# A change to a kernel

A Trainium2 kernel in raw Bass. Each change is traced through the code before it is run; then its result is given, and at the end why.

## The inputs

From the reference program:

~~~python
D_MODEL = 2048
BATCH = 1
SEQ = 128
DEPTH = 1
DEC_BATCH = 1
DEC_SEQ = 512
PAST_LEN = 128
GRID_W = 64
RET_HEADS = 8
RET_DK = 128
RET_DV = 128
D_RET = RET_HEADS * RET_DV
HG_HEADS = 8
HG_DK = 128
HG_DV = 128
D_HG = HG_HEADS * HG_DV
D_MIX = D_RET + D_HG
N_IN_PARTS = 9
D_IN = N_IN_PARTS * 1024
CHUNK = 64
ROPE_BASE = 10000.0
EPS = 1e-6
kernel_name = 'bidir_retention_hgrn2_hybrid_step'
F32 = jnp.float32
_drawn_inputs = setup_inputs
def setup_inputs(seed: int = 0) -> dict:
    key = jax.random.key(seed)
    ks = jax.random.split(key, 20)
    nrm = jax.random.normal
    state_ret_shape = (DEC_BATCH, DEPTH, RET_HEADS, RET_DK, RET_DV)
    state_hg_shape = (DEC_BATCH, DEPTH, HG_HEADS, HG_DK, HG_DV)
    base_decay = jnp.log(2.0 ** (-5.0 - jnp.arange(RET_HEADS, dtype=F32)))
    return {
        'x_prompt': nrm(ks[0], (BATCH, SEQ, D_MODEL), F32),
        'x_sample': nrm(ks[1], (DEC_BATCH, DEC_SEQ, D_MODEL), F32),
        'state_ret_fwd': nrm(ks[2], state_ret_shape, F32),
        'state_ret_bwd': nrm(ks[3], state_ret_shape, F32),
        'state_hgrn_fwd': nrm(ks[4], state_hg_shape, F32),
        'state_hgrn_bwd': nrm(ks[5], state_hg_shape, F32),
        'c': nrm(ks[6], (DEC_BATCH, D_MODEL), F32),
        'c_ctx': nrm(ks[7], (D_MODEL,), F32),
        'norm_w': 1.0 + 0.02 * nrm(ks[8], (DEPTH, D_MODEL), F32),
        'w_ada': 0.5 * D_MODEL ** -0.5 * nrm(ks[9], (DEPTH, D_MODEL, 3 * D_MODEL), F32),
        'b_ada': 0.02 * nrm(ks[10], (DEPTH, 3 * D_MODEL), F32),
        'w_in': D_MODEL ** -0.5 * nrm(ks[11], (DEPTH, D_MODEL, D_IN), F32),
        'ret_decay': base_decay[None, None, :] + 0.1 * nrm(ks[12], (DEPTH, 2, RET_HEADS), F32),
        'hg_lower_bounds': 0.1 * nrm(ks[13], (2, DEPTH + 1, D_HG), F32),
        'hg_norm_w': 1.0 + 0.02 * nrm(ks[14], (DEPTH, HG_DV), F32),
        'w_out': D_MIX ** -0.5 * nrm(ks[15], (DEPTH, D_MIX, D_MODEL), F32),
        'final_norm_w': 1.0 + 0.02 * nrm(ks[16], (D_MODEL,), F32),
    }
def setup_inputs(seed=0):
    import zlib
    import numpy as np
    out = dict(_drawn_inputs(seed))
    spreads = {}
    factors = {'state_hgrn_fwd': 5.947, 'state_hgrn_bwd': 6.983, 'hg_norm_w': 8.0, 'final_norm_w': 2.905}
    for name, (base, spread) in spreads.items():
        noise = np.random.default_rng([zlib.crc32(name.encode()), seed]).standard_normal(out[name].shape)
        drawn = base * np.exp(spread * noise) if base else spread * noise
        out[name] = __import__('jax').numpy.asarray(drawn.astype(out[name].dtype))
    for name, factor in factors.items():
        out[name] = (out[name] * factor).astype(out[name].dtype)
    return out
~~~

## The kernel

This version passes the check below. Parts that the changes do not touch are left out, as marked.

~~~python
from contextlib import ExitStack
import concourse.bass as bass
from concourse import mybir
P = 128
D_MODEL = 2048
KT = D_MODEL // P
CTX, LAT = 128, 512
T = CTX + LAT
TILES = T // P
HALF = T // 2
HEADS = 8
PARTS = 9
HEAD_COLS = HEADS * P
CHUNKS = 2 * PARTS
KC = KT // 2
CHUNK_COLS = KC * P
WIDE = 512
WK = CHUNK_COLS // WIDE
WCHUNKS = KT // WK
# ... lines 20 to 32 left out
LEVELS = 7
PRODUCTS = LEVELS + 1
# ... lines 35 to 55 left out
def layer(nc, x_prompt, x_sample, s_ret_f, s_ret_b, s_hg_f, s_hg_b, c, c_ctx, norm_w, w_ada, b_ada,
# ... lines 57 to 59 left out
    with ctx:
        def sb(name, shape, dt=F32):
            return ctx.enter_context(nc.sbuf_tensor(name, shape, dt))
        class Signal:
            def __init__(self, name, each=1):
                self.sem, self.each = ctx.enter_context(nc.semaphore(name)), each
            def at(self, h, k=None):
                return self.each * h + (self.each if k is None else k)
        def due(signal, h, k=None):
            value = signal.at(h, k)
            return not isinstance(value, int) or value > 0
        con = sb("con", [P, NCONST])
        hT_hi = sb("hT_hi", [P, KT, T], F32R)
        hT_lo = sb("hT_lo", [P, KT, T], F32R)
        w_hi = sb("w_hi", [P, 2, CHUNK_COLS], F32R)
        w_lo = sb("w_lo", [P, 2, CHUNK_COLS], F32R)
        small = sb("small", [P, 448])
        AREA = 24320
# ... lines 78 to 84 stand in the diff
        rel = con[:, C_REL:C_REL + REL]
        reset = con[:, C_RESET:C_RESET + T]
# ... lines 87 to 89 left out
        def cols(n):
            used[0] += n
            assert used[0] <= AREA, used[0]
            return area[:, used[0] - n:used[0]]
# ... lines 94 to 99 left out
        RET0 = used[0]
        rq, rk, rvT = cols(T), cols(T), cols(T)
        rtok = cols(T).rearrange("p (t d) -> p t d", d=P)
        rsg = cols(T)
        strip = cols(REL)
        sT = cols(4 * LAT + P)
        rsq, rr = sT[:, 0:T], sT[:, 2 * LAT:2 * LAT + T]
        rope_q, rope_k = sT[:, 2 * LAT:3 * LAT], sT[:, 3 * LAT:4 * LAT]
        RET1 = used[0]
        rqd = cols(2 * LAT).rearrange("p (s n) -> p s n", s=2)
        graw = area[:, used[0] - 2 * LAT:used[0] - 2 * LAT + T]
# ... lines 111 to 114 left out
        hq = cols(T)
        F = cols(2 * T).rearrange("p (s n) -> p s n", s=2)
        K = cols(2 * T).rearrange("p (s n) -> p s n", s=2)
        B = cols(2 * T).rearrange("p (s n) -> p s n", s=2)
        KL = cols(2 * T).rearrange("p (s n) -> p s n", s=2)
        hsq, hr = KL[:, 0, :], KL[:, 1, :]
        kltok = cols(8 * P).rearrange("p (t d) -> p t d", d=P)
        XE = cols(4 * T).rearrange("p (b s n) -> p b s n", b=2, s=2)
        S = cols(8 * P).rearrange("p (s t d) -> p s t d", s=2, t=4)
        hst = cols(2 * P).rearrange("p (s n) -> p s n", s=2)
        htok = cols(T).rearrange("p (t d) -> p t d", d=P)
# ... lines 126 to 131 stand in the diff
        ada_raw = area[:, SLOT0:SLOT0 + ADA_SLOTS * D_MODEL].rearrange("p (s n) -> p s n", s=ADA_SLOTS)
        gate_raw = ada_raw[:, ADA_SLOTS - GATE_SLOTS:ADA_SLOTS, :]
        M0 = SLOT0 + ADA_SLOTS * D_MODEL
        gate_row = area[:, M0:M0 + WIDE]
        cs = area[:, M0 + WIDE:M0 + 2 * WIDE].rearrange("p (k m) -> p k m", k=KT)
        mod_row = area[:, M0 + 2 * WIDE:M0 + 3 * WIDE]
        vec_in = area[0:VECS, M0 + 3 * WIDE:M0 + 3 * WIDE + P]
        vecT = area[:, M0 + 3 * WIDE + P:M0 + 3 * WIDE + P + 3 * KT]
# ... lines 140 to 150 stand in the diff
        gated = rqd
        c_raw = sc(2 * KT).rearrange("p (w k) -> p w k", w=2)
# ... lines 153 to 187 left out
        landed = [Signal(f"landed{j}", 16 * CHUNKS // 3) for j in range(3)]
        wt_hi, wt_lo, wt_used = Signal("wt_hi", CHUNKS), Signal("wt_lo", CHUNKS), Signal("wt_used", CHUNKS)
# ... lines 190 to 194 left out
        r_tok = Signal("r_tok", 2)
        r_sT = Signal("r_sT", 5)
# ... lines 197 to 203 stand in the diff
        h_klx, h_eb, h_ekl = Signal("h_klx"), Signal("h_eb"), Signal("h_ekl")
        h_dec, h_qr, h_kl = Signal("h_dec"), Signal("h_qr"), Signal("h_kl")
        h_tok, h_kltok, h_state = Signal("h_tok"), Signal("h_kltok"), Signal("h_state")
        h_S = Signal("h_S", 3)
        xq, xa, xe = Signal("xq", LEVELS), Signal("xa", LEVELS), Signal("xe", LEVELS)
        lq, la = Signal("lq", LEVELS), Signal("la", PRODUCTS)
        h_sT = Signal("h_sT", PRODUCTS)
# ... lines 211 to 218 stand in the diff
        res_in = [Signal(f"res_in{nb}", 4 * 16) for nb in range(OUT_BLOCKS)]
        fnw_in, weighted = Signal("fnw_in", 16), Signal("weighted", (OUT_BLOCKS - 1) * TILES)
# ... lines 221 to 243 left out
        def ctx_scores(h, level):
            return ps[:, BB if h is not None or level == 0 else DD, 0:P]
        def ctx_sums(h):
            return ps[:, BB, 0:P] if h is not None else ps[:, DD, P:2 * P]
        def low_by(k):
            return k % 2
# ... lines 250 to 256 stand in the diff
            def load_ada(c):
                group, k = c // KT, c % KT
# ... lines 259 to 271 left out
            for t in range(TILES):
                src = x_prompt[0] if t == 0 else x_sample[0, (t - 1) * P:t * P, :]
                sp.dma_start(x_in[:, t, :], src).then_inc(x_landed[t].sem, 16)
# ... lines 275 to 278 left out
            sp.dma_start(vec_in[4 * HEADS:4 * HEADS + 2 * KT, :], b_ada[0, 0:2 * D_MODEL].rearrange("(r d) -> r d", d=P)).then_inc(vec_landed.sem, 16)
# ... lines 280 to 283 left out
            for g in range(4):
                sp.dma_start(gate_row[g * QUAD:g * QUAD + 2, :],
                             b_ada[0:1, 2 * D_MODEL + g * WIDE:2 * D_MODEL + (g + 1) * WIDE].broadcast_to([2, WIDE])).then_inc(g_bias.sem, 16)
            def load(h, n):
                if n < 3:
                    if not (isinstance(h, int) and h == 0):
                        if due(wt_lo, h - 1, CHUNKS + n - 2):
                            sp.wait_ge(wt_lo.sem, wt_lo.at(h - 1, CHUNKS + n - 2))
                else:
                    if due(wt_lo, h, n - 2):
                        sp.wait_ge(wt_lo.sem, wt_lo.at(h, n - 2))
# ... lines 295 to 298 left out
            def store_states(h, new_f, new_b, buf, ready, stored):
                sp.wait_ge(ready.sem, ready.at(h))
                for s, new in enumerate((new_f, new_b)):
                    sp.dma_start(new[0, 0, bass.ds(h, 1)].rearrange("h d v -> (h d) v"), buf[:, s, :]).then_inc(stored.sem, 16)
            def items(n, h, prev):
                if n == 2 and prev is None:
                    sp.dma_start(con[:, NSTART:NCONST], consts[:, NSTART:NCONST]).then_inc(con_in.sem, 16)
                if prev is None and n >= 1:
                    for k in gate_chunks(n - 1):
                        load_gate(k)
                if n == 14 and prev is None:
                    sp.wait_ge(gate_ready.sem, gate_ready.at(0))
                    for w in range(2):
                        sp.dma_start(gate_dram[w].rearrange("(g n) -> g n", g=4), gate_row[w:P:QUAD, :]).then_inc(gate_stored.sem, 16)
# ... lines 313 to 320 stand in the diff
                    for s, old in enumerate((s_ret_f, s_ret_b)):
                        sp.dma_start(rS0[:, s, :], old[0, 0, bass.ds(h, 1)].rearrange("h d v -> (h d) v")).then_inc(r_S0.sem, 16)
                if n == 8 and prev is not None:
                    store_states(prev, n_hg_f, n_hg_b, hst, h_state, h_state_stored)
                if n == 9 and h is not None:
                    sp.wait_ge(r_k.sem, r_k.at(h))
                    if prev is not None:
                        sp.wait_ge(r_stored.sem, r_stored.at(prev))
                    for src, dst in ((rq, rope_q), (rk, rope_k)):
                        for p in range(0, P, ROTARY):
# ... lines 331 to 338 stand in the diff
                    if prev is None:
                        sp.wait_ge(g_used.sem, g_used.at(KT - 1))
                    for s, old, at in ((0, s_hg_f, 0), (1, s_hg_b, 3)):
                        sp.dma_start(S[:, s, at, :], old[0, 0, bass.ds(h, 1)].rearrange("h d v -> (h d) v")).then_inc(h_S0.sem, 16)
            def head(h, prev):
                for n in range(CHUNKS):
                    load(h, n)
                    items(n, h, prev)
            head(0, None)
            head(1, 0)
# ... lines 349 to 370 stand in the diff
                sp.dma_start(raw[:, m % 2, :].rearrange("p (k n) -> p k n", k=WK),
# ... lines 372 to 390 stand in the diff
                at = slice(nb * WIDE, (nb + 1) * WIDE)
                sp.dma_start(x_res[:, 0, at], x_prompt[0, :, at]).then_inc(res_in[nb].sem, 16)
                sp.dma_start(x_res[:, 1:TILES, at], x_sample[0, :, at].rearrange("(t p) n -> p t n", p=P)).then_inc(res_in[nb].sem, 16)
# ... lines 394 to 400 stand in the diff
                    load_residual(i // 2)
                if i == 2 * OUT_BLOCKS:
                    sp.dma_start(fnw, final_norm_w.rearrange("(l n) -> l n", l=1).broadcast_to([P, D_MODEL])).then_inc(fnw_in.sem, 16)
                load_w_out(m)
# ... lines 405 to 410 left out
            sp.wait_ge(r_state_stored.sem, r_state_stored.at(last))
            sp.wait_ge(h_state_stored.sem, h_state_stored.at(last))
        @block.scalar
        def _(act):
# ... lines 415 to 436 left out
            for k in range(0, KT, 2):
# ... lines 438 to 440 left out
                act.activation(x_in[:, 0, tile_cols(k)], ps[:, bank + 1, 0:P], ACT.Copy).then_inc(x_evac[0].sem, 1)
            def high_input(k):
                act.wait_ge(h_mod.sem, h_mod.at(k))
                act.activation(tiles(hT_hi[:, k, :]), x_in[:, :, tile_cols(k)], ACT.Copy).then_inc(h_hi.sem, 1)
            for k in range(ADA_K):
                high_input(k)
            def split(h, n):
                act.wait_ge(landed[n % 3].sem, landed[n % 3].at(h, 16 * (n // 3 + 1)))
                if n >= 2:
                    if due(wt_used, h, n - 1):
                        act.wait_ge(wt_used.sem, wt_used.at(h, n - 1))
                elif not (isinstance(h, int) and h == 0):
                    if due(wt_used, h - 1, CHUNKS + n - 1):
                        act.wait_ge(wt_used.sem, wt_used.at(h - 1, CHUNKS + n - 1))
                act.activation(w_hi[:, n % 2, :], raw[:, n % 3, :], ACT.Copy).then_inc(wt_hi.sem, 1)
            def projected(h, i):
                act.wait_ge(wt_used.sem, wt_used.at(h, 2 * i + 2))
            def gate_columns(prev):
                projected(prev, 8)
                act.wait_ge(pe_ro.sem, pe_ro.at(prev))
                act.activation(halves(graw), proj(8), ACT.Copy).then_inc(h_graw.sem, 1)
            def items(n, h, prev):
                if prev is not None:
                    if n == 0:
                        act.wait_ge(pe_rss.sem, pe_rss.at(prev))
                        act.activation(rr[:, P:T], ps[:, C, :], ACT.Ln, scale=1.0 / P, bias=eps_col)
                        act.activation(rr[:, 0:P], ps[:, DD, 0:P], ACT.Ln, scale=1.0 / P, bias=eps_col).then_inc(r_rms.sem, 1)
# ... lines 468 to 475 stand in the diff
                        if due(pe_ho, prev - 1):
# ... lines 477 to 482 stand in the diff
                        act.activation(kltok[:, 4:8, :], tiles(ps[:, DD, :]), ACT.Copy).then_inc(h_kltok.sem, 1)
                    if n == 3:
                        act.wait_ge(pe_hu.sem, pe_hu.at(prev))
                        if due(h_state_stored, prev - 1):
                            act.wait_ge(h_state_stored.sem, h_state_stored.at(prev - 1))
                        act.activation(hst[:, 0, :], ps[:, C, 0:P], ACT.Copy)
                        act.activation(hst[:, 1, :], ps[:, DD, 0:P], ACT.Copy).then_inc(h_state.sem, 1)
                    if 1 <= n <= LEVELS:
# ... lines 491 to 493 left out
                        x = XE[:, level % 2]
                        act.activation(x, x, ACT.Exp).then_inc(xe.sem, 1)
# ... lines 496 to 499 left out
                    if n == 12:
                        act.wait_ge(pe_hss.sem, pe_hss.at(prev))
                        act.activation(hr[:, P:T], ps[:, A, :], ACT.Ln, scale=1.0 / P, bias=eps_col)
                        act.activation(hr[:, 0:P], ctx_sums(h), ACT.Ln, scale=1.0 / P, bias=eps_col).then_inc(h_rms.sem, 1)
                        act.wait_ge(h_rms.sem, h_rms.at(prev, 1))
                        act.activation(hr, hr, ACT.Exp, scale=-0.5).then_inc(h_rms.sem, 1)
                if h is None:
                    return
                if n == 2:
# ... lines 509 to 511 left out
                    act.activation(halves(rq), proj(0), ACT.Copy).then_inc(r_q.sem, 1)
                if n == 4:
                    projected(h, 1)
                    act.activation(halves(rk), proj(1), ACT.Copy, scale=DK_SCALE).then_inc(r_k.sem, 1)
                if n == 6:
                    projected(h, 2)
# ... lines 518 to 525 stand in the diff
                    if due(pe_level, h - 1):
                        act.wait_ge(pe_level.sem, pe_level.at(h - 1))
                    act.activation(halves(hq), proj(4), ACT.Copy).then_inc(h_q.sem, 1)
# ... lines 529 to 534 left out
                if n == 16:
# ... lines 536 to 538 left out
                    act.activation(halves(hvT), proj(7), ACT.Copy).then_inc(h_v.sem, 1)
                if n == 13:
# ... lines 541 to 544 left out
                    if due(h_silu, h - 1):
                        act.wait_ge(h_silu.sem, h_silu.at(h - 1))
# ... lines 547 to 551 left out
                if n == 14:
                    act.wait_ge(pe_rtok.sem, pe_rtok.at(h))
                    act.activation(rtok[:, 1:TILES, :], tiles(ps[:, C, :]), ACT.Copy)
                    act.activation(rtok[:, 0, :], ps[:, DD, 0:P], ACT.Copy).then_inc(r_tok.sem, 1)
# ... lines 556 to 562 left out
                if n == 17:
# ... lines 564 to 566 left out
                    if due(r_state_stored, h - 1):
                        act.wait_ge(r_state_stored.sem, r_state_stored.at(h - 1))
                    act.activation(rst, ps[:, DD, 0:2 * P].rearrange("p (s n) -> p s n", s=2), ACT.Copy).then_inc(r_state.sem, 1)
# ... lines 570 to 573 left out
            def head(h, prev):
                for n in range(CHUNKS):
# ... lines 576 to 578 left out
                    if prev is None and n == 1:
                        for k in range(ADA_K, KT):
                            high_input(k)
                    if n == 0:
                        if prev is not None:
                            items(CHUNKS - 1, prev, None)
                    else:
                        items(n - 1, h, prev)
            head(0, None)
            head(1, 0)
            with act.Fori(2, HEADS) as h:
                head(h, h - 1)
# ... lines 591 to 617 stand in the diff
                nb, t = m // TILES, evac_order(m // TILES)[m % TILES]
                act.wait_ge(d_ev.sem, d_ev.at(0, m + 1))
# ... lines 620 to 628 left out
            def finish_left(t):
# ... lines 630 to 632 left out
                act.activation(x, x, ACT.Copy, scale=rstd_o[:, t:t + 1]).then_inc(y_left[1].sem, 1)
# ... lines 634 to 649 left out
        def _(dve):
# ... lines 651 to 745 left out
            def low_input(k):
                dve.wait_ge(h_hi.sem, h_hi.at(k))
                v.tensor_tensor(tiles(hT_lo[:, k, :]), x_in[:, :, tile_cols(k)], tiles(hT_hi[:, k, :].bitcast(F32)),
                                ALU.subtract).then_inc(h_lo[0].sem, 1)
# ... lines 750 to 760 left out
            def split(h, n):
                dve.wait_ge(wt_hi.sem, wt_hi.at(h, n + 1))
                v.tensor_tensor(w_lo[:, n % 2, :], raw[:, n % 3, :], w_hi[:, n % 2, :].bitcast(F32),
                                ALU.subtract).then_inc(wt_lo.sem, 1)
# ... lines 765 to 770 stand in the diff
                        dve.wait_ge(r_rms.sem, r_rms.at(prev, 2))
                        v.tensor_tensor(rr[:, P:T], ps[:, A, :], rr[:, P:T], ALU.mult)
                        v.tensor_tensor(rr[:, 0:P], ps[:, BB, 0:P], rr[:, 0:P], ALU.mult).then_inc(r_out.sem, 1)
                        dve.wait_ge(r_out.sem, r_out.at(prev, 1))
                        dve.wait_ge(r_silu.sem, r_silu.at(prev))
                        v.tensor_tensor(rr, rr, rsg, ALU.mult).then_inc(r_out.sem, 1)
                        dve.wait_ge(h_eb.sem, h_eb.at(prev))
                        v.tensor_copy(dec[:, 0, :], tiles(F[:, 0, :])[:, :, P - 1])
                        v.tensor_copy(dec[:, 1, :], tiles(F[:, 1, :])[:, :, 0]).then_inc(h_dec.sem, 1)
                        dve.wait_ge(h_dec.sem, h_dec.at(prev))
# ... lines 781 to 795 stand in the diff
                        buf = XE[:, level % 2, 0, :]
                        bf, bb, x = blocks(B[:, 0, :], level), blocks(B[:, 1, :], level), blocks(buf, level)
# ... lines 798 to 800 left out
                        v.tensor_tensor(x[:, :, half:2 * half], bf[:, :, half:2 * half],
# ... lines 802 to 809 stand in the diff
                        if due(pe_ho, prev - 1):
                            dve.wait_ge(pe_ho.sem, pe_ho.at(prev - 1))
                        for i in range(3):
                            v.scalar_tensor_tensor(out=S[:, 0, i + 1, :], in0=S[:, 0, i, :], scalar=dec[:, 0, i + 1:i + 2],
                                                   in1=ps[:, C, tile_cols(i + 1)], op0=ALU.mult, op1=ALU.add)
                            v.scalar_tensor_tensor(out=S[:, 1, 2 - i, :], in0=S[:, 1, 3 - i, :], scalar=dec[:, 1, 4 - i:5 - i],
                                                   in1=ps[:, DD, tile_cols(3 - i)], op0=ALU.mult, op1=ALU.add).then_inc(h_S.sem, 1)
                            dve.wait_ge(h_S.sem, h_S.at(prev, i + 1))
                    if 3 <= n < 3 + PRODUCTS:
# ... lines 819 to 831 left out
                        else:
# ... lines 833 to 838 stand in the diff
                        v.scalar_tensor_tensor(out=hr[:, 0:P], in0=ps[:, DD, 0:P], scalar=hnw, in1=hr[:, 0:P],
                                               op0=ALU.mult, op1=ALU.mult).then_inc(h_out.sem, 1)
                        dve.wait_ge(h_out.sem, h_out.at(prev, 1))
                        v.tensor_tensor(hr, hr, hsg, ALU.mult).then_inc(h_out.sem, 1)
                if h is None:
                    return
                if n == GATE_STEPS and prev is None:
                    dve.wait_ge(g_used.sem, g_used.at(KT - 1))
                    dve.wait_ge(g_bias.sem, g_bias.at(0))
                    v.tensor_tensor(gate_row, ps[:, DD, :], gate_row, ALU.add).then_inc(gate_ready.sem, 1)
                if n == 8:
                    dve.wait_ge(r_eg.sem, r_eg.at(h))
                    v.tensor_scalar(rsg, rsg, 1.0, None, ALU.add).then_inc(r_silu.sem, 1)
                    dve.wait_ge(r_silu.sem, r_silu.at(h, 1))
                    reciprocal_half(rsg, 0, r_silu)
                if n == 9:
                    reciprocal_half(rsg, 1, r_silu)
                    dve.wait_ge(r_silu.sem, r_silu.at(h, 3))
                    v.tensor_tensor(halves(rsg), halves(rsg), proj(3), ALU.mult).then_inc(r_silu.sem, 1)
                if n == 12:
# ... lines 859 to 865 left out
                    v.tensor_scalar(strip, rel, 0.0, lg[:, bass.ds(h, 1)], ALU.max, ALU.mult).then_inc(strip_x.sem, 1)
                    v.tensor_scalar(tmp, rel, 0.0, nlg[:, bass.ds(h + HEADS, 1)], ALU.min, ALU.mult).then_inc(strip_x.sem, 1)
                    dve.wait_ge(strip_x.sem, strip_x.at(h, 2))
                    v.tensor_tensor(strip, strip, tmp, ALU.add).then_inc(strip_x.sem, 1)
                if n == 13:
# ... lines 871 to 876 left out
                    v.tensor_tensor(rk[:, P:T], rk[:, P:T], rope_k, ALU.add).then_inc(roped.sem, 1)
                    dve.wait_ge(strip_e.sem, strip_e.at(h))
                    diag = strip[:, REL - LAT:REL - LAT + P]
                    v.tensor_tensor(diag, diag, ident, ALU.add).then_inc(strip_i.sem, 1)
                if 12 <= n <= 15:
                    s, odd = (n - 12) // 2, n % 2
                    buf, at = F[:, s, :], 5 * s
                    col = bass.ds(s * HEADS + h, 1)
                    if odd == 0:
                        dve.wait_ge(h_ez.sem, h_ez.at(h, s + 1))
                        v.tensor_scalar(buf, buf, 1.0, None, ALU.add).then_inc(h_gate.sem, 1)
                        dve.wait_ge(h_gate.sem, h_gate.at(h, at + 1))
                        reciprocal_half(buf, 0, h_gate)
                    else:
                        reciprocal_half(buf, 1, h_gate)
                        dve.wait_ge(h_gate.sem, h_gate.at(h, at + 3))
                        v.tensor_scalar(buf, buf, oml[:, col], lb[:, col], ALU.mult, ALU.add).then_inc(h_gate.sem, 1)
# ... lines 894 to 896 left out
                        v.tensor_scalar(K[:, s, :], buf, -1.0, 1.0, ALU.mult, ALU.add).then_inc(h_gate.sem, 1)
# ... lines 898 to 910 left out
                if n == 15:
                    dve.wait_ge(h_log.sem, h_log.at(h, 1))
                    v.tensor_tensor_scan(B[:, 0, :], reset, F[:, 0, :], 0.0, ALU.mult, ALU.add).then_inc(h_scan.sem, 1)
                if n == 17:
                    dve.wait_ge(h_log.sem, h_log.at(h, 2))
                    v.tensor_tensor_scan(B[:, 1, ::-1], reset, F[:, 1, ::-1], 0.0, ALU.mult, ALU.add).then_inc(h_scan.sem, 1)
                    dve.wait_ge(h_scan.sem, h_scan.at(h))
                    if due(h_stored, h - 1):
                        dve.wait_ge(h_stored.sem, h_stored.at(h - 1))
                    bf, bb = tiles(B[:, 0, :]), tiles(B[:, 1, :])
                    v.tensor_tensor(tiles(KL[:, 0, :]), bf[:, :, P - 1:P].broadcast_to([P, TILES, P]), bf, ALU.subtract)
                    v.tensor_tensor(tiles(KL[:, 1, :]), bb[:, :, 0:1].broadcast_to([P, TILES, P]), bb, ALU.subtract).then_inc(h_klx.sem, 1)
            def head(h, prev):
                for n in range(CHUNKS):
# ... lines 925 to 928 left out
                    if n == 0:
                        if prev is not None:
                            items(CHUNKS - 1, prev, None)
                    else:
                        items(n - 1, h, prev)
# ... lines 934 to 936 left out
                head(h, h - 1)
# ... lines 938 to 954 stand in the diff
                nb, t = m // TILES, evac_order(m // TILES)[m % TILES]
# ... lines 956 to 971 left out
            def add_part(m):
# ... lines 973 to 975 left out
                v.tensor_tensor(x, x, gated[:, m % 2, :], ALU.add).then_inc(d_ev.sem, 1)
# ... lines 977 to 1029 left out
        def _(pool):
            g = nc.gpsimd
            def items(n, h, prev):
                if prev is not None:
                    if n == 0:
                        pool.wait_ge(h_ekl.sem, h_ekl.at(prev))
                        g.tensor_tensor(KL, KL, K, ALU.mult).then_inc(h_kl.sem, 1)
                    if 1 <= n <= LEVELS:
                        level = n - 1
                        half = P >> (level + 1)
                        buf = XE[:, level % 2, 1, :]
                        bf, bb, x = blocks(B[:, 0, :], level), blocks(B[:, 1, :], level), blocks(buf, level)
                        kf, kb = blocks(K[:, 0, :], level), blocks(K[:, 1, :], level)
                        nblk = T // (2 * half)
                        left, right = slice(0, half), slice(half, 2 * half)
                        pool.wait_ge(h_scan.sem, h_scan.at(prev))
                        if due(pe_level, prev, level - 1):
                            pool.wait_ge(pe_level.sem, pe_level.at(prev, level - 1))
                        g.tensor_tensor(x[:, :, left], bf[:, :, half - 1:half].broadcast_to([P, nblk, half]), bf[:, :, left], ALU.subtract)
                        g.tensor_tensor(x[:, :, right], bb[:, :, half:half + 1].broadcast_to([P, nblk, half]), bb[:, :, right],
                                        ALU.subtract).then_inc(xa.sem, 1)
                        pool.wait_ge(xe.sem, xe.at(prev, level + 1))
                        g.tensor_tensor(x[:, :, left], x[:, :, left], kf[:, :, left], ALU.mult)
                        g.tensor_tensor(x[:, :, right], x[:, :, right], kb[:, :, right], ALU.mult).then_inc(la.sem, 1)
                    if n == LEVELS + 1:
                        if due(pe_level, prev, LEVELS - 1):
                            pool.wait_ge(pe_level.sem, pe_level.at(prev, LEVELS - 1))
                        g.tensor_tensor(XE[:, 1, 1, :], K[:, 0, :], K[:, 1, :], ALU.add).then_inc(la.sem, 1)
                if h is None:
                    return
                if n == 13:
                    if prev is None:
                        pool.wait_ge(con_in.sem, con_in.at(0))
                    pool.wait_ge(swapped.sem, swapped.at(h))
                    g.tensor_tensor(rq[:, P:T], rq[:, P:T], cos, ALU.mult)
                    g.tensor_tensor(rk[:, P:T], rk[:, P:T], cos, ALU.mult).then_inc(rope_cos.sem, 1)
                if n == 15:
                    pool.wait_ge(r_dec.sem, r_dec.at(h))
                    pool.wait_ge(roped.sem, roped.at(h))
                    for s in range(2):
                        i = g.tensor_tensor(rqd[:, s, :], rqd[:, s, :], rq[:, P:T], ALU.mult)
                    i.then_inc(r_qdec.sem, 1)
# ... lines 1072 to 1093 left out
        def _(pe):
# ... lines 1095 to 1170 left out
            def stage(n, h, prev):
                if prev is not None:
# ... lines 1173 to 1185 left out
                    if n == 2:
# ... lines 1187 to 1192 left out
                        ins.then_inc(pe_hu.sem, 1)
                    if 2 <= n < 2 + PRODUCTS:
# ... lines 1195 to 1197 left out
                        if level < LEVELS:
                            pe.wait_ge(lq.sem, lq.at(prev, level + 1))
# ... lines 1200 to 1208 left out
                        if h is None and level == 1:
                            pe.wait_ge(h_S.sem, h_S.at(prev))
                            pe.wait_ge(h_state.sem, h_state.at(prev))
                        tile_scores(level, ctx_scores(h, level), keys[:, 0:P], q[:, 0:P]).then_inc(pe_level.sem, 1)
                    if n == 10:
# ... lines 1214 to 1216 left out
                        pe.wait_ge(h_state.sem, h_state.at(prev))
# ... lines 1218 to 1229 left out
                if n == 13:
# ... lines 1231 to 1233 left out
                    if due(h_out, h - 1, 1):
                        pe.wait_ge(h_out.sem, h_out.at(h - 1, 1))
# ... lines 1236 to 1252 left out
                if n == 16:
                    pe.wait_ge(r_sT.sem, r_sT.at(h))
                    pe.wait_ge(r_qdec.sem, r_qdec.at(h))
                    pe.wait_ge(r_S0.sem, r_S0.at(h))
# ... lines 1257 to 1271 left out
            def head(h, prev):
                for n in range(CHUNKS):
# ... lines 1274 to 1277 left out
                    stage(n, h, prev)
# ... lines 1279 to 1282 left out
            last = HEADS - 1
            def out_tile(nb, j, kk, t):
                m, k = nb * WCHUNKS + j, j * WK + kk
                w = slice(kk * WIDE, (kk + 1) * WIDE)
                out = ps[:, out_bank(nb, t), :]
                mm(out, hT_hi[:, k, tile_cols(t)], w_hi[:, m % 2, w], start=k == 0, stop=False)
# ... lines 1289 to 1318 stand in the diff
                if nb == 1 and t == 3 or nb == 3 and t == 3:
# ... lines 1320 to 1379 left out
    for level in range(1, PRODUCTS):
# ... lines 1381 to 1403 left out
~~~

## The check

Each version is built for the chip and then run in the instruction-level simulator with its race detector on. The run must end, and the outputs must be finite and agree with the reference within bounds. A version can fail by a data race, a semaphore race, a deadlock, NaN or inf, wrong values, a read of memory that it has not written, or a refusal by the build. The simulator fills memory that was never written with NaN and refuses most reads of bytes that still belong to an earlier tile. The race detector takes semaphore waits and drains, with what follows from them, as order. Queue order serves between TensorE's matmuls and transposes, except in the row-tile case below; on another engine it does not order a compute instruction's write after an earlier compute instruction's read, whatever the distance. It also counts as data races, when nothing orders them, two engines on one PSUM bank and 32-partition quadrant, reads included; two matmuls from different row tiles of one tiling mode into one bank and quadrant; and two Pool instructions in which different Q7 cores both read or both write the same 16 partitions, the cores being counted from each operand's start partition. A wait on an engine's compute instruction covers its earlier compute instructions. Most reads of SBUF or PSUM bytes last written under another tensor's name are refused, padding included.

## Change 1, to the kernel above

~~~diff
--- before.py
+++ after.py
@@ -78,7 +78,8 @@
         area = sb("area", [P, AREA])
         ps = ctx.enter_context(nc.psum_tensor("ps", [P, 8, 512], F32))
         gate_dram = nc.dram_tensor("gate_scratch", (2, D_MODEL), F32).ap()
-        o_dram = nc.dram_tensor("o_scratch", (2 * HEADS, P, T), F32).ap()
+        o_hi_dram = nc.dram_tensor("o_hi_scratch", (2 * HEADS, P, T), F32).ap()
+        o_lo_dram = nc.dram_tensor("o_lo_scratch", (2 * HEADS, P, T), F32).ap()
         ident = con[:, C_IDENT:C_IDENT + P]
         ones = con[:, C_ONES:C_ONES + P]
         cos, sin = con[:, C_COS:C_COS + LAT], con[:, C_SIN:C_SIN + LAT]
@@ -126,6 +127,8 @@
         hsT = cols(T)
         hsg = cols(T)
         hvT = cols(T)
+        rr_hi, rr_lo = rsg.bitcast(F32R), rr.bitcast(F32R)
+        hr_hi, hr_lo = hsg.bitcast(F32R), hr.bitcast(F32R)
         X0 = 3 * CHUNK_COLS
         x_in = area[:, X0:X0 + TILES * D_MODEL].rearrange("p (t n) -> p t n", t=TILES)
         SLOT0 = X0 + TILES * D_MODEL
@@ -140,11 +143,9 @@
         bias_cols = vecT[:, 0:2 * KT].rearrange("p (s k) -> p s k", s=2)
         nw = vecT[:, 2 * KT:3 * KT]
         assert M0 + 3 * WIDE + 2 * P <= AREA
-        STAGES = 9
-        o_raw = area[:, RET0:RET0 + STAGES * T].rearrange("p (s n) -> p s n", s=STAGES)
         gates = area[:, RET0:RET0 + 2 * D_MODEL].rearrange("p (s n) -> p s n", s=2)
         fnw = area[:, RET0 + 2 * D_MODEL:RET0 + 3 * D_MODEL]
-        assert RET0 + 3 * D_MODEL <= RET1 and RET0 + STAGES * T <= RET1
+        assert RET0 + 3 * D_MODEL <= RET1
         x_res = area[:, HG0:HG0 + TILES * D_MODEL].rearrange("p (t n) -> p t n", t=TILES)
         junk_out = area[:, HG0 + TILES * D_MODEL:HG0 + TILES * D_MODEL + WIDE]
         assert HG0 + TILES * D_MODEL + WIDE <= used[0]
@@ -197,7 +198,8 @@
         r_sq, r_state, r_rms, r_out = Signal("r_sq"), Signal("r_state"), Signal("r_rms", 2), Signal("r_out", 2)
         swapped, pe_rtok, pe_rs = Signal("swapped", 2 * P // ROTARY * 16), Signal("pe_rtok"), Signal("pe_rs", 5)
         pe_ro, pe_rss = Signal("pe_ro"), Signal("pe_rss")
-        r_S0, r_stored, r_state_stored = Signal("r_S0", 32), Signal("r_stored", 16), Signal("r_state_stored", 32)
+        r_high, r_low, h_high, h_low = Signal("r_high"), Signal("r_low"), Signal("h_high"), Signal("h_low")
+        r_S0, r_stored, r_state_stored = Signal("r_S0", 32), Signal("r_stored", 32), Signal("r_state_stored", 32)
         h_q, h_ez, h_v = Signal("h_q"), Signal("h_ez", 2), Signal("h_v")
         h_graw, h_eg, h_silu = Signal("h_graw"), Signal("h_eg"), Signal("h_silu", 4)
         h_gate, h_log, h_scan = Signal("h_gate", 10), Signal("h_log", 2), Signal("h_scan", 2)
@@ -211,8 +213,8 @@
         h_sq, h_rms, h_out = Signal("h_sq"), Signal("h_rms", 2), Signal("h_out", 2)
         pe_htok, pe_hkl, pe_hu, pe_level = Signal("pe_htok"), Signal("pe_hkl"), Signal("pe_hu"), Signal("pe_level", PRODUCTS)
         pe_ho, pe_hss = Signal("pe_ho"), Signal("pe_hss")
-        h_S0, h_stored, h_state_stored = Signal("h_S0", 32), Signal("h_stored", 16), Signal("h_state_stored", 32)
-        o_landed = [Signal(f"o_landed{j}", 16) for j in range(STAGES)]
+        h_S0, h_stored, h_state_stored = Signal("h_S0", 32), Signal("h_stored", 32), Signal("h_state_stored", 32)
+        o_landed = [Signal(f"o_landed{j}", 32) for j in range(2 * HEADS - 1)]
         o_hi, o_lo = Signal("o_hi"), Signal("o_lo")
         d_landed = [Signal(f"d_landed{j}", 16) for j in range(2)]
         d_hi, d_lo, d_used = Signal("d_hi", WCHUNKS), Signal("d_lo", WCHUNKS), Signal("d_used", WCHUNKS)
@@ -250,7 +252,7 @@
         def gate_chunks(n):
             return range(n * KT // GATE_STEPS, (n + 1) * KT // GATE_STEPS) if n < GATE_STEPS else range(0)
         def split_at(n):
-            return (n - 2,) if 2 <= n < 2 + WCHUNKS else ()
+            return (n - 2,) if 4 <= n < 2 + WCHUNKS else ()
         block = ctx.enter_context(nc.Block())
         @block.sync
         def _(sp):
@@ -313,8 +315,9 @@
                 if n == 4 and prev is not None:
                     store_states(prev, n_ret_f, n_ret_b, rst, r_state, r_state_stored)
                 if n == 6 and prev is not None:
-                    sp.wait_ge(r_out.sem, r_out.at(prev))
-                    sp.dma_start(o_dram[bass.ds(prev, 1)].rearrange("h d t -> (h d) t"), rr).then_inc(r_stored.sem, 16)
+                    sp.wait_ge(r_low.sem, r_low.at(prev))
+                    sp.dma_start(o_hi_dram[bass.ds(prev, 1)].rearrange("h d t -> (h d) t"), rsg).then_inc(r_stored.sem, 16)
+                    sp.dma_start(o_lo_dram[bass.ds(prev, 1)].rearrange("h d t -> (h d) t"), rr).then_inc(r_stored.sem, 16)
                 if n == 6 and h is not None:
                     if due(pe_ro, h - 1):
                         sp.wait_ge(pe_ro.sem, pe_ro.at(h - 1))
@@ -331,8 +334,9 @@
                             q = p ^ ROTARY
                             sp.dma_start(dst[p:p + ROTARY, :], src[q:q + ROTARY, P:T]).then_inc(swapped.sem, 16)
                 if n == 17 and prev is not None:
-                    sp.wait_ge(h_out.sem, h_out.at(prev))
-                    sp.dma_start(o_dram[bass.ds(prev + HEADS, 1)].rearrange("h d t -> (h d) t"), hr).then_inc(h_stored.sem, 16)
+                    sp.wait_ge(h_low.sem, h_low.at(prev))
+                    sp.dma_start(o_hi_dram[bass.ds(prev + HEADS, 1)].rearrange("h d t -> (h d) t"), hsg).then_inc(h_stored.sem, 16)
+                    sp.dma_start(o_lo_dram[bass.ds(prev + HEADS, 1)].rearrange("h d t -> (h d) t"), hr).then_inc(h_stored.sem, 16)
                 if n == 17 and h is not None:
                     if due(pe_ho, h - 1):
                         sp.wait_ge(pe_ho.sem, pe_ho.at(h - 1))
@@ -349,22 +353,19 @@
             with sp.Fori(2, HEADS) as h:
                 head(h, h - 1)
             last = HEADS - 1
-            items(4, None, last)
-            items(6, None, last)
             def load_o(kt):
-                if kt >= STAGES:
-                    if due(o_lo, kt - STAGES):
-                        sp.wait_ge(o_lo.sem, o_lo.at(kt - STAGES))
                 if kt < HEADS:
-                    sp.wait_ge(r_stored.sem, r_stored.at(kt))
+                    sp.wait_ge(wt_used.sem, wt_used.at(last, CHUNKS - 1))
+                    sp.wait_ge(r_stored.sem, r_stored.at(last - 1))
                 else:
-                    if due(h_stored, kt - HEADS):
-                        sp.wait_ge(h_stored.sem, h_stored.at(kt - HEADS))
-                sp.dma_start(o_raw[:, kt % STAGES, :], o_dram[kt]).then_inc(o_landed[kt % STAGES].sem, 16)
+                    sp.wait_ge(wt_used.sem, wt_used.at(last))
+                    sp.wait_ge(h_stored.sem, h_stored.at(last - 1))
+                sp.dma_start(hT_hi[:, kt, :].bitcast(F32), o_hi_dram[kt]).then_inc(o_landed[kt].sem, 16)
+                sp.dma_start(hT_lo[:, kt, :].bitcast(F32), o_lo_dram[kt]).then_inc(o_landed[kt].sem, 16)
             def load_w_out(m):
                 nb, j = min(m // WCHUNKS, OUT_BLOCKS - 1), m % WCHUNKS
                 if m < 2:
-                    sp.wait_ge(wt_lo.sem, wt_lo.at(last))
+                    sp.wait_ge(wt_lo.sem, wt_lo.at(last, CHUNKS - 2 + m))
                 else:
                     if due(d_lo, 0, m - 1):
                         sp.wait_ge(d_lo.sem, d_lo.at(0, m - 1))
@@ -372,19 +373,17 @@
                              w_out_v[:, j * WK:(j + 1) * WK, nb * WIDE:(nb + 1) * WIDE]).then_inc(d_landed[m % 2].sem, 16)
             load_w_out(0)
             load_w_out(1)
-            for kt in range(STAGES):
-                if kt == 0:
-                    sp.wait_ge(r_out.sem, r_out.at(last))
-                if kt == STAGES - 1:
-                    sp.wait_ge(r_stored.sem, r_stored.at(last))
+            for kt in range(HEADS - 1):
                 load_o(kt)
+            items(4, None, last)
             load_w_out(2)
+            load_o(8)
+            load_o(9)
+            load_w_out(3)
             items(8, None, last)
-            for m in range(3, 3 + (2 * HEADS - 1 - STAGES) // 2):
-                load_o(STAGES + 2 * (m - 3))
-                load_o(STAGES + 2 * (m - 3) + 1)
-                load_w_out(m)
-            for m in range(m + 1, WCHUNKS + 2):
+            for kt in range(10, 2 * HEADS - 1):
+                load_o(kt)
+            for m in range(4, WCHUNKS + 2):
                 load_w_out(m)
             sp.wait_ge(h_state_stored.sem, h_state_stored.at(last))
             def load_residual(nb):
@@ -394,7 +393,7 @@
                 for w in range(2):
                     sp.dma_start(gates[:, w, at], gate_dram[w:w + 1, at].broadcast_to([P, WIDE])).then_inc(res_in[nb].sem, 16)
             sp.wait_ge(gate_stored.sem, gate_stored.at(0))
-            sp.wait_ge(o_lo.sem, o_lo.at(2 * HEADS - 1))
+            sp.wait_ge(o_lo.sem, o_lo.at(1))
             for m in range(WCHUNKS + 2, OUT_CHUNKS):
                 i = m - WCHUNKS - 2
                 if i % 2 == 0 and i // 2 < OUT_BLOCKS:
@@ -468,8 +467,8 @@
                         act.wait_ge(r_rms.sem, r_rms.at(prev, 1))
                         act.activation(rr, rr, ACT.Exp, scale=-0.5).then_inc(r_rms.sem, 1)
                         act.wait_ge(h_graw.sem, h_graw.at(prev))
-                        if due(h_out, prev - 1):
-                            act.wait_ge(h_out.sem, h_out.at(prev - 1))
+                        if due(h_stored, prev - 1):
+                            act.wait_ge(h_stored.sem, h_stored.at(prev - 1))
                         act.activation(hsg, graw, ACT.Exp, scale=-1.0).then_inc(h_eg.sem, 1)
                     if n == 1:
                         act.wait_ge(pe_htok.sem, pe_htok.at(prev))
@@ -477,6 +476,12 @@
                             act.wait_ge(pe_ho.sem, pe_ho.at(prev - 1))
                         act.activation(htok[:, 1:TILES, :], tiles(ps[:, A, :]), ACT.Copy)
                         act.activation(htok[:, 0, :], ps[:, BB, 0:P], ACT.Copy).then_inc(h_tok.sem, 1)
+                    if n == 1 and h is not None:
+                        act.wait_ge(r_out.sem, r_out.at(prev))
+                        act.activation(rr_hi, rr, ACT.Copy).then_inc(r_high.sem, 1)
+                    if n == 13 and h is not None:
+                        act.wait_ge(h_out.sem, h_out.at(prev))
+                        act.activation(hr_hi, hr, ACT.Copy).then_inc(h_high.sem, 1)
                     if n == 2:
                         act.wait_ge(pe_hkl.sem, pe_hkl.at(prev))
                         act.activation(kltok[:, 0:4, :], tiles(ps[:, C, :]), ACT.Copy)
@@ -518,8 +523,8 @@
                     act.activation(halves(rvT), proj(2), ACT.Copy).then_inc(r_v.sem, 1)
                 if n == 8:
                     projected(h, 3)
-                    if due(r_out, h - 1):
-                        act.wait_ge(r_out.sem, r_out.at(h - 1))
+                    if due(r_stored, h - 1):
+                        act.wait_ge(r_stored.sem, r_stored.at(h - 1))
                     act.activation(halves(rsg), proj(3), ACT.Exp, scale=-1.0).then_inc(r_eg.sem, 1)
                 if n == 10:
                     projected(h, 4)
@@ -591,27 +596,27 @@
             last = HEADS - 1
             items(CHUNKS - 1, last, None)
             def split_o(kt):
-                if kt == 2 * HEADS - 1:
-                    act.wait_ge(h_out.sem, h_out.at(last))
-                    src = hr
-                else:
-                    act.wait_ge(o_landed[kt % STAGES].sem, o_landed[kt % STAGES].at(kt // STAGES))
-                    src = o_raw[:, kt % STAGES, :]
-                if kt == 0:
-                    act.wait_ge(wt_used.sem, wt_used.at(last))
+                src, done = (rr, r_out) if kt == HEADS - 1 else (hr, h_out)
+                act.wait_ge(done.sem, done.at(last))
+                act.wait_ge(wt_used.sem, wt_used.at(last))
                 act.activation(hT_hi[:, kt, :], src, ACT.Copy).then_inc(o_hi.sem, 1)
             def split_w(m):
                 act.wait_ge(d_landed[m % 2].sem, d_landed[m % 2].at(m // 2))
                 if m >= 2:
                     if due(d_used, 0, m - 1):
                         act.wait_ge(d_used.sem, d_used.at(0, m - 1))
+                else:
+                    act.wait_ge(wt_used.sem, wt_used.at(last, CHUNKS - 1 + m))
                 act.activation(w_hi[:, m % 2, :], raw[:, m % 2, :], ACT.Copy).then_inc(d_hi.sem, 1)
+            split_w(0)
             gate_columns(last)
             for n in range(13):
                 items(n, None, last)
+                if n == 1:
+                    split_w(1)
+                if n == 2:
+                    split_o(HEADS - 1)
                 for j in split_at(n):
-                    for kt in range(WK * j, min(WK * j + WK, 2 * HEADS - 1)):
-                        split_o(kt)
                     split_w(j)
             split_o(2 * HEADS - 1)
             def square(m):
@@ -765,6 +770,20 @@
             def reciprocal_half(buf, half, signal):
                 part = buf[:, half * HALF:(half + 1) * HALF]
                 v.reciprocal(part, part).then_inc(signal.sem, 1)
+            def own_decay(h, level):
+                buf = XE[:, level % 2, 0, :]
+                dve.wait_ge(xe.sem, xe.at(h, level + 1))
+                v.tensor_tensor(buf, buf, hq, ALU.mult).then_inc(lq.sem, 1)
+            def silu(h, step):
+                if step == 0:
+                    dve.wait_ge(h_eg.sem, h_eg.at(h))
+                    v.tensor_scalar(hsg, hsg, 1.0, None, ALU.add).then_inc(h_silu.sem, 1)
+                    dve.wait_ge(h_silu.sem, h_silu.at(h, 1))
+                    reciprocal_half(hsg, 0, h_silu)
+                if step == 1:
+                    reciprocal_half(hsg, 1, h_silu)
+                    dve.wait_ge(h_silu.sem, h_silu.at(h, 3))
+                    v.tensor_tensor(hsg, hsg, graw, ALU.mult).then_inc(h_silu.sem, 1)
             def items(n, h, prev):
                 if prev is not None:
                     if n == 0:
@@ -781,15 +800,14 @@
                         for s in range(2):
                             i = v.tensor_tensor(F[:, s, :], F[:, s, :], hq, ALU.mult)
                         i.then_inc(h_qr.sem, 1)
-                    if n == 10:
-                        dve.wait_ge(h_eg.sem, h_eg.at(prev))
-                        v.tensor_scalar(hsg, hsg, 1.0, None, ALU.add).then_inc(h_silu.sem, 1)
-                        dve.wait_ge(h_silu.sem, h_silu.at(prev, 1))
-                        reciprocal_half(hsg, 0, h_silu)
-                    if n == 11:
-                        reciprocal_half(hsg, 1, h_silu)
-                        dve.wait_ge(h_silu.sem, h_silu.at(prev, 3))
-                        v.tensor_tensor(hsg, hsg, graw, ALU.mult).then_inc(h_silu.sem, 1)
+                    if h is not None:
+                        silu(prev, n - 10)
+                    if n == 2 and h is not None:
+                        dve.wait_ge(r_high.sem, r_high.at(prev))
+                        v.tensor_tensor(rr_lo, rr, rr_hi.bitcast(F32), ALU.subtract).then_inc(r_low.sem, 1)
+                    if n == 14 and h is not None:
+                        dve.wait_ge(h_high.sem, h_high.at(prev))
+                        v.tensor_tensor(hr_lo, hr, hr_hi.bitcast(F32), ALU.subtract).then_inc(h_low.sem, 1)
                     if 1 <= n <= LEVELS:
                         level = n - 1
                         half = P >> (level + 1)
@@ -802,8 +820,10 @@
                                         bf[:, :, half - 1:half].broadcast_to([P, nblk, half]), ALU.subtract)
                         v.tensor_tensor(x[:, :, 0:half], bb[:, :, 0:half],
                                         bb[:, :, half:half + 1].broadcast_to([P, nblk, half]), ALU.subtract).then_inc(xq.sem, 1)
-                        dve.wait_ge(xe.sem, xe.at(prev, level + 1))
-                        v.tensor_tensor(buf, buf, hq, ALU.mult).then_inc(lq.sem, 1)
+                        if h is None:
+                            silu(prev, n - 1)
+                        if n < 3:
+                            own_decay(prev, level)
                     if n == 3:
                         dve.wait_ge(pe_hu.sem, pe_hu.at(prev))
                         dve.wait_ge(h_S0.sem, h_S0.at(prev))
@@ -833,6 +853,8 @@
                             dve.wait_ge(h_sT.sem, placed)
                             v.copy_predicated(out, mask(level).unsqueeze(1).broadcast_to([P, TILES - 1, P]), tiles(ps[:, A, :]))
                             v.copy_predicated(hsT[:, 0:P], mask(level), ctx_scores(h, level)).then_inc(h_sT.sem, 1)
+                    if 3 <= n <= LEVELS:
+                        own_decay(prev, n - 1)
                     if n == 12:
                         dve.wait_ge(h_rms.sem, h_rms.at(prev, 2))
                         v.scalar_tensor_tensor(out=hr[:, P:T], in0=ps[:, C, :], scalar=hnw, in1=hr[:, P:T], op0=ALU.mult, op1=ALU.mult)
@@ -938,17 +960,20 @@
             last = HEADS - 1
             items(CHUNKS - 1, last, None)
             def split_o(kt):
-                dve.wait_ge(o_hi.sem, o_hi.at(kt))
-                src = hr if kt == 2 * HEADS - 1 else o_raw[:, kt % STAGES, :]
-                v.tensor_tensor(hT_lo[:, kt, :], src, hT_hi[:, kt, :].bitcast(F32), ALU.subtract).then_inc(o_lo.sem, 1)
+                dve.wait_ge(o_hi.sem, o_hi.at(kt // HEADS))
+                v.tensor_tensor(hT_lo[:, kt, :], rr if kt == HEADS - 1 else hr, hT_hi[:, kt, :].bitcast(F32),
+                                ALU.subtract).then_inc(o_lo.sem, 1)
             def split_w(m):
                 dve.wait_ge(d_hi.sem, d_hi.at(0, m + 1))
                 v.tensor_tensor(w_lo[:, m % 2, :], raw[:, m % 2, :], w_hi[:, m % 2, :].bitcast(F32), ALU.subtract).then_inc(d_lo.sem, 1)
+            split_w(0)
             for n in range(13):
                 items(n, None, last)
+                if n == 1:
+                    split_w(1)
+                if n == 3:
+                    split_o(HEADS - 1)
                 for j in split_at(n):
-                    for kt in range(WK * j, min(WK * j + WK, 2 * HEADS - 1)):
-                        split_o(kt)
                     split_w(j)
             split_o(2 * HEADS - 1)
             def gate_part(m):
@@ -1289,30 +1314,49 @@
                 mm(out, hT_hi[:, k, tile_cols(t)], w_lo[:, m % 2, w], start=False, stop=False)
                 return mm(out, hT_lo[:, k, tile_cols(t)], w_hi[:, m % 2, w], start=False, stop=k == KT - 1)
             def first_block(j, kk, tokens=range(TILES)):
+                kt = WK * j + kk
                 pe.wait_ge(d_lo.sem, d_lo.at(0, j + 1))
-                pe.wait_ge(o_lo.sem, o_lo.at(WK * j + kk))
-                if j == 0 and kk == 0:
+                if kt % HEADS == HEADS - 1:
+                    pe.wait_ge(o_lo.sem, o_lo.at(kt // HEADS))
+                else:
+                    pe.wait_ge(o_landed[kt].sem, o_landed[kt].at(0))
+                if kt == 0:
                     pe.wait_ge(h_graw.sem, h_graw.at(last))
                     pe.wait_ge(h_v.sem, h_v.at(last))
                 for t in tokens:
                     i = out_tile(0, j, kk, t)
                 if kk == WK - 1 and TILES - 1 in tokens:
                     i.then_inc(d_used.sem, 1)
-            for n in range(12):
-                stage(n, None, last)
-                if n == 2:
-                    for kk in range(WK):
-                        first_block(0, kk, range(TILES - 1))
-                if n == 3:
-                    for kk in range(WK):
-                        first_block(0, kk, range(TILES - 1, TILES))
-                    first_block(1, 0)
-                if 4 <= n < 10:
-                    if n > 4:
-                        first_block(n - 3, 0)
-                    if n < 9:
-                        first_block(n - 3, 1)
-            first_block(WCHUNKS - 2, 1)
+            own, shared = range(TILES - 1), range(TILES - 1, TILES)
+            first_block(0, 0, own)
+            stage(0, None, last)
+            first_block(0, 1, own)
+            stage(1, None, last)
+            first_block(1, 0, own)
+            stage(2, None, last)
+            first_block(1, 1, own)
+            stage(3, None, last)
+            for j in range(2):
+                for kk in range(WK):
+                    first_block(j, kk, shared)
+            stage(4, None, last)
+            first_block(2, 0)
+            stage(5, None, last)
+            first_block(2, 1)
+            first_block(3, 0)
+            stage(6, None, last)
+            first_block(3, 1)
+            first_block(4, 0)
+            stage(7, None, last)
+            first_block(4, 1)
+            first_block(5, 0)
+            stage(8, None, last)
+            first_block(5, 1)
+            stage(9, None, last)
+            first_block(6, 0)
+            stage(10, None, last)
+            first_block(6, 1)
+            stage(11, None, last)
             first_block(WCHUNKS - 1, 0)
             first_block(WCHUNKS - 1, 1)
             def bank_read(nb, t):
~~~

### Trace

1. The diff, in its order.
- DRAM scratch: `o_dram` becomes `o_hi_dram` and `o_lo_dram`. New views `rr_hi`/`rr_lo` lie over `rsg`/`rr`, and `hr_hi`/`hr_lo` over `hsg`/`hr`. `o_raw` goes.
- Signals: four new (`r_high`, `r_low`, `h_high`, `h_low`); `r_stored`/`h_stored` go to 32; `o_landed` becomes 15 signals of 32.
- `split_at` starts at 4.
- SP: two stores per head half; `load_o` goes straight into `hT_hi`/`hT_lo`; order of the tail changes.
- ACT: high parts at n=1 and n=13; `h_stored`/`r_stored` waits before `hsg`/`rsg`; `split_w(0)`, `split_w(1)`, `split_o(7)` early.
- DVE: `silu`, `own_decay`, low parts at n=2 and n=14, new tail.
- PE: `first_block` interleaved from before `stage(0)`.

2. Operands. `rr_hi` is an SBUF view of `area` that ACT writes; `rr_lo` is written in place by a DVE subtract with identical element order. The DMAs use `bitcast(F32)` on `hT`, and `rsg`/`rr` are F32, so no cast arises, which the Trainium skill's DMA page would restrict to GpSimd. The stored bits are already rounded by the F32R writes and are copied unchanged. No SBUF tensor grows; ten more semaphores are added, total not printed.

3. Retention half, prev=0 in `head(1, 0)`. DVE n=0 ends `rr = rr*rsg` with `r_out`=2. ACT n=1 waits `r_out.at(0)`=2, then overwrites `rsg`: the reader is finished. DVE n=2 waits `r_high`=1, then overwrites `rr`. SP n=6 waits `r_low`=1 and stores both. Does a next writer come early? ACT n=8 writes `rsg` after `r_stored.at(h-1)`=32. Rope DMAs into `sT` wait `r_stored.at(prev)`=32, both stores in full. Closed for h=1, and for h=7: 7*32=224.

4. HGRN half. `h_out`=2 at DVE n=12; ACT n=13 writes `hsg`; DVE n=14 writes `hr`; SP n=17 stores after `h_low`. `KL` is rewritten in DVE item 17 after `h_stored.at(h-1)`. `hsg` is rewritten by ACT in item n=0 of the following head after `h_stored.at(prev - 1)`; for prev=0 `due` gives at(-1)=0 and nothing was stored. For last, `h_stored.at(6)`=224, met by the stores in `head(7, 6)`. Can one signal mix two heads? The next `h_low` follows `h_klx`, which waited for the former total. Whether `tmp` lies over `rsg` or `hsg` is in left-out lines; no printed line says so.

5. `load_o`. Rows stored are 0..6 and 8..14; rows loaded are the same. kt<8 waits `wt_used.at(7, 17)`, so chunks 0..16 are consumed. Is `hT[:, 0:7]` still read by chunk 17? With KC=8 and two chunks per part, chunk 17 is the second half, k=8..15 (the loop body itself is left out). kt>=8 waits all 18. `o_landed[kt]` gets two DMAs and PE waits for 32, the full count that the skill's DMA page asks for. kt=7 and kt=15 are written by ACT/DVE after `wt_used.at(last)`.

6. Weight slots. Raw slot 0 last held chunk 15: `wt_lo.at(last, 16)` covers it. Slot 1 held chunk 16: 17 covers it. `w_hi` slot 0 last held chunk 16: `wt_used` 17; slot 1 chunk 17: 18. DVE writes `w_lo` after `d_hi`, hence after the same. Counts match.

7. Does PE hang before `stage(0)`? `first_block(0, 0, own)` needs `d_lo`=1, `o_landed[0]`, `h_graw(last)`, `h_v(last)`. ACT: item 17, `split_w(0)`, then `gate_columns`, which waits `pe_ro(last)`. DVE does `split_w(0)` before item 0. Is `pe_ro` inside `stage(0)`? The line that increments is left out, but `n == 16` with `h` waits `r_sT`, `r_qdec` and `r_S0`, the inputs of that sum, so it belongs to the head already run. SP needs `wt_lo` 16 and 17, `wt_used` 17 and `r_stored` 224. No circle in the printed lines.

8. PSUM. `own` is t=0..3. In the former order these were written after stage 2 while scores use A and BB, and states C and DD; so they are the four projection banks. `h_graw` and `h_v` guard the last two projections. Stages 0 to 2 show evacuations only from A, BB, C, DD. The `shared` tile still comes after `stage(3)`. Did an older wait order it behind DVE's read of level 0 in BB? The removed `o_lo` waits were met by DVE's tail at n=2, before DVE item 3, so they gave no such order; it comes from stage 3 itself, whose lines are unchanged.

9. The tail by hand. `first_block(1, 0, own)` before `stage(2)` needs `d_lo`=2: DVE after item 1. Item 1 needs `xe`=1 beyond base, from ACT item 1 and Pool, with `pe_htok` from an earlier stage. `stage(3)` waits `h_S` (DVE item 3, before `own_decay(last, 2)`) and `h_state` (ACT item 3, before its exp); both need `pe_hu` of stage 2. Then `d_used` reaches 1 and 2 after the shared tiles.
ACT `split_w(2)` at n=4 needs `d_used`=1: met after stage 3. PE `first_block(2, 0)` after stage 4 needs `d_lo`=3: DVE item 4 needs only levels up to 1. Middle: `split_w(4)` at n=6 needs `d_used`=3, after stage 5; `first_block(4, 0)` follows stage 6. Last: `split_w(7)` at n=9 needs `d_used`=6, after stage 8; `d_lo`=8 before the final blocks. `o_lo.at(0)`=1 for kt=7 and at(1)=2 for kt=15. SP `load_w_out(3)` needs `d_lo`=2, before `first_block(4, 0)` needs `o_landed[8]`, issued earlier still.

10. `own_decay` order. n=1,2 run levels 0,1; n=3..7 run levels 2..6, so `lq` counts in order to 7. PE at stage n uses level n-2, whose `lq` came in item n-1. The XE slot is rewritten two levels later, after the `pe_level` wait. Products at n=3 read level 0, which PE finished without level 2. `silu` for last runs at n=1,2 after `h_eg`: 1+1+1+1=4 increments, as declared; for other heads at 10 and 11.

11. Residual loads over RET0 and HG0 follow `o_lo.at(1)`=2, so both `split_o` reads of `rr` and `hr` are finished; the old stores were waited for in `load_o`. Each block's matmuls start at k=0 in both own and shared banks.

12. Forecast: the riskiest new access is the DMA into `hT_hi[:, 0:7]` during the last chunk, closed by `wt_used.at(last, CHUNKS - 1)`. The remaining doubt is in left-out lines: `tmp`, `pe_ro`, and builder views on F32R bytes filled by DMA. No fault is met on the printed lines.

Verdict before the run: it passes the check (chance of passing: 80 in 100).

### Result

The version failed with a data race.

~~~text
PsumBankConflict: PSUM bank conflict (core 0): DVE READ(ps) and the earlier Activation READ(ps) both use PSUM bank 6, partitions 0-31, and nothing orders them: the earlier instruction is Activation instruction #103 and engine DVE is only synchronized with Activation instructions through #102.
Prior Instruction I-886 : ACT Activation wait:S[pe_hu]>=1 out=[dt.float32@area_set+21504:[[24320, 128], [1, 128]]] in=[dt.float32@ps_set+3072:[[4096, 128], [1, 128]], 0, 1, 0] func=ActivationFunctionType.Copy 
Current Instruction I-1858 : DVE TensorScalarPtr wait:S[h_S0]>=32 out=[dt.float32@area_set+20608:[[24320, 128], [1, 128]]] in=[dt.float32@area_set+20480:[[24320, 128], [1, 128]], dt.float32@small_set+382:[[448, 128], [1, 1]], dt.float32@ps_set+3200:[[4096, 128], [1, 128]]] op0=AluOpType.mult reverse0=False op1=AluOpType.add reverse1=False apply_transpose=False is_tensor_scalar_addr=False is_scalar_tensor_tensor=True is_tensor_tensor_scan=False negate_second_output=False 
~~~

## Trying a fix

The message sets DVE's first `S` update (I-1858, reading `ps_set+3200`) against ACT's `hst[:, 0, :]` copy (I-886, instruction #103, reading `ps_set+3072`). Both lie in bank 6, `C`. Both sides wait for `pe_hu`, which does not order one against the other. Before the change, DVE item 3 first waited for `xe.at(prev, 3)`. ACT issues that exponential after both `hst` copies, so the wait ordered the reads. Moving the wait into `own_decay(prev, n - 1)`, below the `S` updates, removed that order; DVE has only passed the second exponential, consistent with #102. The updates' `DD` reads face the second `hst` copy alike. A repair must put both copies before the loop. Waiting for `h_state` does so and keeps `own_decay` late. No other printed place shows this slip.

~~~diff
--- before.py
+++ after.py
@@ -828,4 +828,5 @@
                         dve.wait_ge(pe_hu.sem, pe_hu.at(prev))
                         dve.wait_ge(h_S0.sem, h_S0.at(prev))
+                        dve.wait_ge(h_state.sem, h_state.at(prev))
                         if due(pe_ho, prev - 1):
                             dve.wait_ge(pe_ho.sem, pe_ho.at(prev - 1))
~~~

`h_state` is raised by the second `hst` copy, and a wait on it covers the first, so the reads of `C` and `DD` are ordered. Its count is `prev + 1`. ACT reaches the copies without any result of DVE item 3, and the earlier version already waited past them, so no circle arises. No space or semaphore is added. The remaining risk is a second fault in the reordered tail, chiefly around the shared bank or left-out waits. Chance of passing: 84 in 100.

The patched version passed the check.

The run confirms the cause and the cure; the patched version was not run on a chip. The new wait gives up the overlap of DVE's `S` updates with the two `hst` copies, and `own_decay` stays late. "A repair must put both copies before the loop" is too strict: an order in which ACT's copies wait for the updates would also separate the reads. "DVE has only passed the second exponential, consistent with #102" is false: in `head(1, 0)` the `rq` copy, `act.activation(halves(rq), proj(0), ACT.Copy)`, lies between that Exp and #103, so #102 is a later instruction.

## Why change 1 failed

The rule is in the check: two engines on one PSUM bank and 32-partition quadrant are a race, reads included, and only semaphore waits and drains give order. A semaphore that starts both readers orders neither against the other. What protected these lines before the change was a wait written for another purpose, `xe`, since a wait on an engine's compute instruction covers its earlier compute instructions.

The Trainium skill's PSUM page agrees: ScalarE and VectorE reads overlapping in one bank and quadrant raise `PSUM_COLLISION` and mostly return wrong data. By that page a run on the chip would raise this error when the two reads overlap; this version was not run there.

The trace in hindsight. Step 10 is where the fault is missed. Its statement "n=1,2 run levels 0,1; n=3..7 run levels 2..6, so `lq` counts in order to 7" is true, but for the moved product it checks only its own counts and data. It never asks what the moved `xe` wait had ordered for the DVE lines that used to follow it.

Step 9 came close: it names "`h_S` (DVE item 3, before `own_decay(last, 2)`)" and "`h_state` (ACT item 3, before its exp)", but uses both only to rule out a hang. Side by side they show both engines reading C and DD from a common start, and `h_state` is the very signal that the patched version waits for.

Step 8 asks about banks only between PE and its evacuations, not between the two readers. Step 12 therefore names the wrong riskiest access. Its sentence "No fault is met on the printed lines" is false, and so is its placing of the remaining doubt in left-out lines.

ACT's `hst` copies, the Exp behind them, DVE's `n == 3` block and the moved call are all printed.

To carry over. When a wait moves past other instructions on its engine, list every memory access it used to precede and find what now orders each against the conflicting accesses of other engines. In PSUM, two engines' accesses to one bank and quadrant conflict even when both are reads, and a common producer's semaphore does not separate them.
